# A change to a kernel

A Trainium2 kernel in Tile for eight cores. Each change is traced through the code before it is run; then its result is given, and at the end why.

## The inputs

From the reference program:

~~~python
D_MODEL = 2048
BATCH = 1
SEQ = 256
DEPTH = 1
MEM_LEN = 256
D_ATTN = D_MODEL // 2
D_POOL = D_MODEL - D_ATTN
DIFF_HEAD_DIM = 128
N_DIFF_HEADS = D_ATTN // (2 * DIFF_HEAD_DIM)
D_IN = 3 * D_ATTN + D_POOL
POOL_WINDOWS = (2, 4, 8, 16)
N_POOL_GROUPS = len(POOL_WINDOWS)
POOL_GROUP_DIM = D_POOL // N_POOL_GROUPS
N_XATTN_HEADS = 4
XATTN_HEAD_DIM = D_MODEL // N_XATTN_HEADS
D_FF = -(-8 * D_MODEL // (3 * 256)) * 256
Q_BLOCK = 128
EPS = 1e-6
NEG_INF = -1e30
kernel_name = "hymba_diffattn_pool_hybrid"
_drawn_inputs = setup_float32
def setup_float32(seed: int = 0) -> dict:
    key = jax.random.key(0)
    ks = jax.random.split(key, 24)
    def nrm(k, shape, s):
        return jax.random.normal(k, shape, jnp.float32) * s
    def gain(k, shape):
        return 1.0 + 0.02 * jax.random.normal(k, shape, jnp.float32)
    return {
        "x": nrm(ks[0], (BATCH, SEQ, D_MODEL), 1.0),
        "mem": nrm(ks[1], (BATCH, MEM_LEN, D_MODEL), 1.0),
        "norm_mix": gain(ks[2], (DEPTH, D_MODEL)),
        "w_in": nrm(ks[3], (DEPTH, D_MODEL, D_IN), D_MODEL ** -0.5),
        "lambda_q1": nrm(ks[4], (DEPTH, DIFF_HEAD_DIM), 0.1),
        "lambda_k1": nrm(ks[5], (DEPTH, DIFF_HEAD_DIM), 0.1),
        "lambda_q2": nrm(ks[6], (DEPTH, DIFF_HEAD_DIM), 0.1),
        "lambda_k2": nrm(ks[7], (DEPTH, DIFF_HEAD_DIM), 0.1),
        "subln": gain(ks[8], (DEPTH, 2 * DIFF_HEAD_DIM)),
        "pool_w": nrm(ks[9], (DEPTH, N_POOL_GROUPS, POOL_GROUP_DIM, POOL_GROUP_DIM), POOL_GROUP_DIM ** -0.5),
        "pool_scale": gain(ks[10], (DEPTH, D_POOL)),
        "w_o": nrm(ks[11], (DEPTH, D_MODEL, D_MODEL), D_MODEL ** -0.5),
        "norm_xattn": gain(ks[12], (DEPTH, D_MODEL)),
        "norm_mem": gain(ks[13], (DEPTH, D_MODEL)),
        "wq_x": nrm(ks[14], (DEPTH, D_MODEL, D_MODEL), D_MODEL ** -0.5),
        "wkv_x": nrm(ks[15], (DEPTH, D_MODEL, 2 * D_MODEL), D_MODEL ** -0.5),
        "wo_x": nrm(ks[16], (DEPTH, D_MODEL, D_MODEL), D_MODEL ** -0.5),
        "norm_ffn": gain(ks[17], (DEPTH, D_MODEL)),
        "w_gate": nrm(ks[18], (DEPTH, D_MODEL, D_FF), D_MODEL ** -0.5),
        "w_up": nrm(ks[19], (DEPTH, D_MODEL, D_FF), D_MODEL ** -0.5),
        "w_down": nrm(ks[20], (DEPTH, D_FF, D_MODEL), D_FF ** -0.5),
        "norm_final": gain(ks[21], (D_MODEL,)),
    }
def setup_float32(seed=0):
    import zlib
    import numpy as np
    out = dict(_drawn_inputs(seed))
    spreads = {}
    factors = {'norm_mix': 2.795,
     'lambda_q1': 7.738,
     'subln': 6.254,
     'pool_scale': 5.693,
     'norm_xattn': 8.0,
     'norm_mem': 8.0,
     'norm_ffn': 4.758,
     'norm_final': 2.764}
    for name, (base, spread) in spreads.items():
        noise = np.random.default_rng([zlib.crc32(name.encode()), seed]).standard_normal(out[name].shape)
        drawn = base * np.exp(spread * noise) if base else spread * noise
        out[name] = __import__('jax').numpy.asarray(drawn.astype(out[name].dtype))
    for name, factor in factors.items():
        out[name] = (out[name] * factor).astype(out[name].dtype)
    return out
def setup_inputs():
    return {k: jnp.asarray(v).astype(jnp.bfloat16) for k, v in setup_float32(0).items()}
~~~

## The kernel

This version passes the check below. Parts that the changes do not touch are left out, as marked.

~~~python
import math
import numpy as np
import ml_dtypes
from concourse import mybir
import concourse.bass as bass
from concourse.libnrt import logical_to_physical_core_id
GROUP = [list(range(8))]
EPS = 1e-6
ALL = ("core_a", "core_b", "hbm")
AF = mybir.ActivationFunctionType
OP = mybir.AluOpType
AX = mybir.AxisListType
ET = mybir.EngineType
def input_shard_spec():
    return {
        "w_o": (None, None, ALL),
        "wo_x": (None, None, ALL),
        "w_gate": (None, None, ALL),
        "w_up": (None, None, ALL),
        "w_down": (None, None, ALL),
    }
def _consts():
# ... lines 23 to 25 left out
    for r in range(8):
# ... lines 27 to 29 left out
        for i in range(2):
# ... lines 31 to 36 left out
            A = np.where((s <= t) & (s > t - wl), 1.0 / cnt, 0.0) - (s == t)
# ... lines 38 to 41 left out
def kernel(tc, ins, outs):
    nc = tc.nc
    bf = mybir.dt.bfloat16
    f32 = mybir.dt.float32
    hf = mybir.dt.float16
    out = outs[0]
    KB = 1024
# ... lines 49 to 51 left out
    pid = nc.partition_id()
# ... lines 53 to 55 left out
    with tc.sbuf_pool(name="sb", bufs=1) as sb, tc.psum_pool(name="ps", bufs=4) as pp:
        cur = [108 * KB]
        def at(off, shape, dt, name):
            return sb.tile(shape, dt, name=name, tag=name, offset=off)
        def new(shape, dt, name):
            n = 4 if dt == f32 else 2
            for s in shape[1:]:
                n *= s
            n = (n + 31) // 32 * 32
            t = at(cur[0], shape, dt, name)
            cur[0] += n
            assert cur[0] <= 200 * KB, (name, cur[0])
            return t
        def bank(dt=f32, tag="bk"):
            return pp.tile([128, 512 if dt == f32 else 1024], dt, name="bank", tag=tag)
        def acc():
            return bank(f32, "acc")
        xt = at(0, [128, 2, 2, 1024], bf, "xt")
        xT = at(8 * KB, [128, 16, 256], hf, "xT")
        mt = at(16 * KB, [128, 2, 2, 1024], bf, "mt")
        mT = at(24 * KB, [128, 16, 256], hf, "mT")
        wi = at(32 * KB, [128, 16, 2, 256], bf, "wi")
        wkv = at(48 * KB, [128, 16, 2, 256], bf, "wkv")
        wo = at(76 * KB, [128, 16, 256], bf, "wo")
        wq = at(84 * KB, [128, 16, 256], bf, "wq")
        wox = at(92 * KB, [128, 16, 256], bf, "wox")
        E1p = new([128, 8, 256], hf, "E1p")
        E1a = new([128, 8, 256], hf, "E1a")
        E2a = new([128, 8, 256], hf, "E2a")
        E2b = new([128, 8, 256], hf, "E2b")
        E2s = new([128, 8, 4], bf, "E2s")
        E3 = [new([128, 8, 256], bf, f"E3{c}") for c in range(2)]
        E4a = new([128, 8, 256], bf, "E4a")
        E4b = new([128, 8, 256], bf, "E4b")
        E4s = new([128, 8, 4], bf, "E4s")
        E5 = [new([128, 8, 256], bf, f"E5{i}") for i in range(5)] + [new([64, 8, 256], bf, "E55")]
        E6 = [new([128, 8, w], bf, f"E6{c}") for c, w in enumerate((258, 128, 130))]
        ORA = new([128, 2, 512], hf, "ORA")
        ORB = new([128, 2, 512], hf, "ORB")
        KVr = new([128, 4, 256], hf, "KVr")
        qR = new([128, 2, 128], hf, "qR")
        cst = new([128, 258], bf, "cst")
        idt = new([128, 128], bf, "idt")
        csth = new([128, 256], hf, "csth")
        idh = new([128, 128], hf, "idh")
        mask = cst[:, 0:256]
        ident = idt[:]
# ... lines 103 to 113 left out
        small = new([128, 96], f32, "small")
        sqa = new([128, 1024], bf, "sqa")
        sqd = at(106 * KB, [128, 1024], bf, "sqd")
        diag = new([128, 2, 128], f32, "diag")
        rsB = new([128, 256], f32, "rsB")
        KVo = new([128, 4, 256], hf, "KVo")
        x1 = new([128, 2, 256], f32, "x1")
        sq2 = new([128, 2, 256], bf, "sq2")
        sc = [0]
        def col(n=1):
            c = small[:, sc[0]:sc[0] + n]
            sc[0] += n
            return c
        SYNC = mybir.DependencyInfo(mybir.DependencyClass.Sync, mybir.DependencyReason.DATA)
        V, A, G, PE = nc.vector, nc.scalar, nc.gpsimd, nc.tensor
        recv = [E1p, E1a, E2a, E2b, E2s, *E3, E4a, E4b, E4s, *E5, *E6, KVr, qR]
        x, mem = ins["x"], ins["mem"]
        V.memset(onesb[:], 1.0)
        G.affine_select(idt[:], onesb[:], [[1, 128]], OP.is_equal, 0.0, base=0, channel_multiplier=-1)
        with tc.collective(replica_groups=GROUP, shared_outs=[t[:] for t in recv] + [ORA[:, 1, :], ORB[:, 1, :]], sems=26) as cc, \
                tc.manual_schedule():
            S = list(cc.sems)
            si = [0]
            def bcast(dst, src, pat="R p f -> S p R f"):
                s = S[si[0]]
                si[0] += 1
                inc = cc.remote_dma_broadcast_einops(dst, src, remote_sem=s, repeat=pat)
                return lambda: cc.wait_inc(s, inc, acquire=[dst])
            def pairx(parts):
                ws = []
                for _ in parts:
                    ws.append(S[si[0]])
                    si[0] += 1
                for arm in tc.SwitchCoreId([ET.Pool], n=128):
                    ph = logical_to_physical_core_id(arm.logical ^ 1, arm.node_id_4)
                    for s, (dst, src) in zip(ws, parts):
                        cc.remote_dma(dst, src, remote_sem=s, pid=ph % 8, routing_id=arm.pa.rid, dma_engine_mask=0xffff)
                return [lambda s=s, dst=dst: cc.wait_inc(s, 16, acquire=[dst]) for s, (dst, src) in zip(ws, parts)]
            def ld(out_, in_, after=None, eng=nc.sync):
                i = eng.dma_start(out=out_, in_=in_)
                if after is not None:
                    tc.add_manual_dep(getattr(i, "ins", i), getattr(after, "ins", after).name, SYNC, reason="pace")
                return i
# ... lines 157 to 167 left out
            for q in range(8):
                ld(wi[:, 2 * q:2 * q + 2, :, :].rearrange("p k s c -> p (k s) c"),
                   wiv[q // 4, :, 4 * (q % 4):4 * (q % 4) + 4, bass.ds(j * 1024 + h * 256, 256)])
                if q == 4:
# ... lines 172 to 174 left out
                    ld(grow[6:8, :], ins["pool_scale"][0, bass.ds(h * 256, 256)].rearrange("(a b) -> a b", b=128))
            ld(cst[:], cdram[bass.ds(pid, 1), :, :].rearrange("a p f -> p (a f)"))
            mparts = [(t, q) for q in range(2) for t in range(2)]
            for t, q in mparts:
                ld(mt[:, q, t, :], mv[:, t, q * 1024:(q + 1) * 1024])
            ld(csth[:], hdram[bass.ds(pid, 1), :, :].rearrange("a p f -> p (a f)"))
            ld(pw[:], ins["pool_w"][0, bass.ds(h, 1), :, :].rearrange("a (t p) f -> p (a t) f", p=128))
            wkvv = ins["wkv_x"][0].rearrange("(a p b) (s c) -> a p (b s) c", a=2, p=128, s=2)
            def ld_wkv(z, after=None):
                k = 2 * z
                ld(wkv[:, k:k + 2, :, :].rearrange("p k s c -> p (k s) c"),
                   wkvv[k // 8, :, 2 * (k % 8):2 * (k % 8) + 4, bass.ds(pid * 256, 256)], after=after)
            wz = new([128, 256], bf, "wz")
            V.memset(wz[:], 0.0)
            def warm(n):
                b = bank()
                for _ in range(n):
                    PE.matmul(b[:, 0:256], wz[:, 0:128], wz[:], start=True, stop=True)
# ... lines 193 to 200 left out
            f0 = col(2)
            def rsqrt(o_, i_, by16=False, bias=0.0):
                A.activation(o_, i_, AF.Ln, bias=epsd if by16 else epsc, scale=1.0 / 256.0 if by16 else 1.0)
                return A.activation(o_, o_, AF.Exp, scale=-0.5, bias=bias)
            def ssq_piece(src, t, q, acc_, on_act):
                s_ = src[:, q, t, :]
                if on_act:
                    A.activation(sqa[:], s_, AF.Square, scale=2048.0 ** -0.5, accum_out=acc_)
                else:
                    V.scalar_tensor_tensor(sqd[:], s_, 1.0 / 2048.0, s_, OP.mult, OP.mult, accum_out=acc_)
            def rowb(rs, c=1.0):
                for t in range(2):
                    V.tensor_scalar(diag[:, t, :], ident, rs[:, t:t + 1], None, OP.mult)
                b = bank()
                for t in range(2):
                    PE.matmul(b[:, t * 128:(t + 1) * 128], ones[:], diag[:, t, :], start=True, stop=True)
                A.activation(rsB[:], b[:, 0:256], AF.Copy, scale=c)
            def xpose(src, dst, g0, q, later=False):
                b = bank(bf)
                for k in range(4):
                    for t in range(2):
                        PE.transpose(b[:, (2 * k + t) * 128:(2 * k + t + 1) * 128],
                                     src[:, q // 2, t, 4 * (q % 2) + k::8], ident)
                bv = b[:].rearrange("p (k f) -> p k f", f=256)
                def act_part():
                    for k in (2, 3):
                        A.activation(dst[:, 4 * q + k, :], bv[:, k, :], AF.Copy, scale=gT[:, g0 + 4 * q + k:g0 + 4 * q + k + 1])
                def dve_part():
                    V.tensor_tensor(dst[:, 4 * q:4 * q + 2, :], bv[:, 0:2, :],
                                    gT[:, g0 + 4 * q:g0 + 4 * q + 2].unsqueeze(2).to_broadcast([128, 2, 256]), OP.mult)
                if later:
                    return dve_part, act_part
                dve_part()
                act_part()
# ... lines 235 to 249 left out
            for k in range(16):
# ... lines 251 to 265 left out
                for t, b in ((0, b0), (1, b1)):
                    PE.matmul(b[:, 0:256], xT[:, k, t * 128:(t + 1) * 128], wi[:, k, 1, :], start=st, stop=sp)
            def sp2(ap):
                return ap.rearrange("p (t f) -> p t f", f=128)
            V.tensor_tensor(ORA[:, 0, 0:256], bq[:, 0:256], rsB[:], OP.mult)
# ... lines 271 to 275 left out
            w_b()
            wov = ins["w_o"][0].rearrange("(k p) c -> p k c", p=128)
            def ld_wo(q, after=None):
                ld(wo[:, 8 * q:8 * q + 8, :], wov[:, 8 * q:8 * q + 8, :], after=after)
            wqv = ins["wq_x"][0].rearrange("(r z p) c -> p r z c", p=128, z=2)
            wqt = wq[:].rearrange("p (r z) c -> p r z c", z=2)
            def ld_wq(z, after=None):
                ld(wqt[:, :, z, :], wqv[:, :, z, bass.ds(pid * 256, 256)], after=after)
            ld_wkv(0, after=gi)
            ld_wkv(1)
            ld_wo(1)
            ld_wkv(2)
            ld_wo(0)
            ssm, rsm = col(4), col(2)
            xpose(mt, mT, 16, 0)
            xpose(mt, mT, 16, 1)
            kvb = [acc() for _ in range(4)]
            def kv(k0, k1, which=(0, 1)):
                for k in range(k0, k1):
                    st, sp = k == 0, k == 15
                    for t in range(2 if 0 in which else 0):
                        PE.matmul(kvb[t][:, 0:256], wkv[:, k, 0, t * 128:(t + 1) * 128], mT[:, k, :], start=st, stop=sp)
                    for t in range(2 if 1 in which else 0):
                        PE.matmul(kvb[2 + t][:, 0:256], mT[:, k, t * 128:(t + 1) * 128], wkv[:, k, 1, :], start=st, stop=sp)
            P = at(100 * KB, [128, 2, 256], hf, "P")
            mx, sm, rc = col(2), col(2), col(2)
            oraf = ORA[:].rearrange("p a f -> p (a f)")
            orbf = ORB[:].rearrange("p a f -> p (a f)")
            bs = [bank(), bank()]
            xpose(mt, mT, 16, 2)
            for m in range(2):
# ... lines 307 to 322 left out
            V.reciprocal(rc[:, 0:1], sm[:, 0:1])
            V.tensor_scalar(wg0[:], P[:, 0, :], rc[:, 0:1], None, OP.mult)
            V.reciprocal(rc[:, 1:2], sm[:, 1:2])
            V.tensor_tensor(rc[:, 1:2], rc[:, 1:2], nlam, OP.mult)
            V.scalar_tensor_tensor(wgt[:], P[:, 1, :], rc[:, 1:2], wg0[:], OP.mult, OP.add)
            t3[0]()
            kv(0, 4)
            bm = bank()
            for d in range(2):
                for c in range(2):
                    PE.matmul(bm[:, d * 128:(d + 1) * 128], pw[:, c, d * 128:(d + 1) * 128], po[:, c, :], start=c == 0, stop=c == 1)
            M1 = new([128, 2, 256], hf, "M1")
            for d in range(2):
                gi = A.activation(M1[:, 0, d * 128:(d + 1) * 128], bm[:, d * 128:(d + 1) * 128], AF.Copy, scale=gT[:, 38 + d:39 + d])
            w1p = bcast(E1p[:], M1[:, 0, :])
            ld_wkv(3, after=gi)
            wT = at(102 * KB + 512, [128, 2, 128], hf, "wT")
            bt = bank(hf)
            for t in range(2):
                PE.transpose(bt[:, t * 128:(t + 1) * 128], wgt[:, t * 128:(t + 1) * 128], identh)
            V.tensor_copy(wT[:], sp2(bt[:, 0:256]))
            bo = bank()
            for d in range(2):
# ... lines 346 to 349 left out
            rsO = at(103 * KB + 512, [128, 128], f32, "rsO")
            A.activation(sqo[:], sp2(bo[:, 0:256]), AF.Square, scale=1.0 / 16.0)
            for d in range(2):
                V.tensor_scalar(og[:, d, :], bo[:, d * 128:(d + 1) * 128], gT[:, 36 + d:37 + d], None, OP.mult)
            kv(4, 5)
            bss = bank()
            for d in range(2):
                PE.matmul(bss[:, 0:128], onesb[:], sqo[:, d, :], start=d == 0, stop=d == 1)
            rsqrt(rsO[:], bss[:, 0:128], bias=l08)
            gi = V.tensor_tensor(sp2(M1[:, 1, :]), og[:], rsO[:].unsqueeze(1).to_broadcast([128, 2, 128]), OP.mult)
            w1a = bcast(E1a[:], M1[:, 1, :])
            w1p()
            w1a()
            ld_wkv(4, after=gi)
            ld_wkv(5)
            ld_wq(0)
            kv(5, 6)
            for q in range(2):
                ssq_piece(mt, 0, q, ssm[:, 2 * q:2 * q + 1], True)
                ssq_piece(mt, 1, q, ssm[:, 2 * q + 1:2 * q + 2], False)
            V.tensor_tensor(ssm[:, 0:2], ssm[:, 0:2], ssm[:, 2:4], OP.add)
            rsqrt(rsm, ssm[:, 0:2], True)
            M2 = new([128, 2, 256], hf, "M2")
            hl2 = new([128, 4], bf, "hl2")
# ... lines 374 to 376 left out
            def ssqs(sq_, hl, Es):
                bq2 = bank()
                for t in range(2):
                    for c in range(2):
                        PE.matmul(bq2[:, t:t + 1], sq_[:, c, t * 128:(t + 1) * 128], o2048[:], start=c == 0, stop=c == 1)
                V.tensor_copy(hl[:, 0:2], bq2[:, 0:2])
                gi = V.tensor_tensor(hl[:, 2:4], bq2[:, 0:2], hl[:, 0:2], OP.subtract)
                return bcast(Es[:], hl[:]), gi
# ... lines 385 to 394 left out
            for ct in range(2):
                cs = slice(ct * 128, (ct + 1) * 128)
                for hh in range(4):
                    for d in range(2):
                        PE.matmul(bb[ct][:, 0:256], wo[:, 2 * hh + d, cs], E1av[:, 4 * hh + d:4 * hh + d + 3:2, :], start=False, stop=hh == 3 and d == 1)
                gi = V.tensor_scalar(M2[:, ct, :], bb[ct][:, 0:256], gT[:, 32 + ct:33 + ct], None, OP.mult)
                A.activation(sq2[:, ct, :], bb[ct][:, 0:256], AF.Square)
                ws.append(bcast((E2a, E2b)[ct][:], M2[:, ct, :]))
            kv(6, 7)
            w, gi = ssqs(sq2, hl2, E2s)
            ws.append(w)
            for ct in range(2):
                A.copy(x1[:, ct, :], bb[ct][:, 0:256])
                V.tensor_scalar(x1g[:, ct, :], x1[:, ct, :], gT[:, 34 + ct:35 + ct], None, OP.mult)
            kv(7, 12)
            rowb(rsm)
            for w in ws:
                w()
            ld_wq(1, after=gi)
            for z in range(6, 8):
                ld_wkv(z)
            woxv = ins["wo_x"][0].rearrange("(r z p) c -> p r z c", p=128, z=2)
            woxt = wox[:].rearrange("p (r z) c -> p r z c", z=2)
            def ld_wox(q, after=None):
                ld(woxt[:, :, q, :], woxv[:, :, q, :], after=after)
            ld_wox(0)
            ld_wox(1)
            def rstd(E, by16):
                ss, rs = col(2), col(2)
                V.reduce_sum(ss, E[:].rearrange("p r (l t) -> p t l r", l=2), AX.XY)
                rsqrt(rs, ss, by16)
                return rs
            qL = at(8 * KB, [128, 2, 128], hf, "qL")
# ... lines 428 to 437 left out
            (w_q,) = pairx([(qR[:], qS[:])])
            rs2 = rstd(E2s, True)
            scl, scl2 = col(1), col(1)
            V.tensor_scalar(scl, rs2[:, 0:1], f0[:, 0:1], 512.0 ** -0.5, OP.mult, OP.mult)
            V.tensor_scalar(scl2, rs2[:, 1:2], f0[:, 1:2], 512.0 ** -0.5, OP.mult, OP.mult)
            V.tensor_tensor(scl, scl, scl2, OP.add)
            kv(12, 16, (0,))
            for t in range(2):
                gi = V.tensor_tensor(KVo[:, t, :], kvb[t][:, 0:256], rsB[:], OP.mult)
            (w_k,) = pairx([(KVr[:, 0:2, :], KVo[:, 0:2, :])])
            kv(12, 16, (1,))
            for t in range(2):
                gi = A.activation(KVo[:, 2 + t, :], kvb[2 + t][:, 0:256], AF.Copy, scale=rsm[:, t:t + 1])
            (w_v,) = pairx([(KVr[:, 2:4, :], KVo[:, 2:4, :])])
            w_q()
            w_k()
            w_v()
            gu = [at((32 + 16 * i) * KB, [128, 2, 16, 256], bf, f"gu{i}") for i in range(3)]
            gv = ins["w_gate"][0].rearrange("(r z p) c -> p r z c", p=128, z=2)
            uv = ins["w_up"][0].rearrange("(r z p) c -> p r z c", p=128, z=2)
            def ld_gu(i, k, up, after=None):
                c0 = (0, 256, 448)[i]
                ld(gu[i][:, up, :, :].rearrange("p (r z) c -> p r z c", z=2)[:, :, k, :], (uv if up else gv)[:, :, k, c0:c0 + 256], after=after)
            ld_gu(0, 0, 0, after=gi)
            bS = bank()
            for d in range(4):
                kk = KVo[:, d, :] if d < 2 else KVr[:, d - 2, :]
                qq = qL[:, d, :] if d < 2 else qR[:, d - 2, :]
                PE.matmul(bS[:, 0:256], qq, kk, start=d == 0, stop=d == 3)
            mx2, sm2 = col(1), col(1)
            V.reduce_max(mx2, bS[:, 0:256], AX.X)
            V.tensor_scalar(mx2, mx2, scl, -1.0, OP.mult, OP.mult)
            px = at(13 * KB, [128, 256], hf, "px")
            pn = at(13 * KB + 512, [128, 256], hf, "pn")
            A.activation(px[:], bS[:, 0:256], AF.Exp, bias=mx2, scale=scl, accum_out=sm2)
            V.reciprocal(sm2, sm2)
            V.tensor_scalar(pn[:], px[:], sm2, None, OP.mult)
            warm(9)
            bt3 = bank(hf)
            for t in range(2):
                PE.transpose(bt3[:, t * 128:(t + 1) * 128], pn[:, t * 128:(t + 1) * 128], identh)
            pT = at(14 * KB, [128, 2, 128], hf, "pT")
            V.tensor_copy(pT[:], sp2(bt3[:, 0:256]))
            M3 = at(15 * KB, [128, 2, 2, 128], bf, "M3")
            ws = []
            for c in range(2):
                b = bank()
                for s, Vt in ((0, KVo), (1, KVr)):
                    for t in range(2):
                        PE.matmul(b[:, s * 128:(s + 1) * 128], Vt[:, 2 + t, c * 128:(c + 1) * 128], pT[:, t, :], start=t == 0, stop=t == 1)
                gi = V.tensor_copy(M3[:, c, :, :], sp2(b[:, 0:256])) if c == 0 else A.copy(M3[:, c, :, :], sp2(b[:, 0:256]))
                ws.append(bcast(E3[c][:], M3[:, c, :, :].rearrange("p a f -> p (a f)")))
            for w in ws:
                w()
            ld_gu(0, 1, 0, after=gi)
            ld_gu(0, 0, 1)
            x2 = at(84 * KB, [128, 2, 256], f32, "x2")
            x2b = at(86 * KB, [128, 2, 256], bf, "x2b")
            M4 = at(87 * KB, [128, 2, 256], bf, "M4")
            hl4 = new([128, 4], bf, "hl4")
            E3v = [E[:].rearrange("p r (s f) -> p (r s) f", s=2) for E in E3]
            warm(18)
            b4 = [bank(), bank()]
            for c, ct, hs in ((0, 0, (0, 1, 2, 3)), (0, 1, (0, 1)), (1, 0, (0, 1, 2, 3)), (0, 1, (2, 3)), (1, 1, (0, 1, 2, 3))):
                cs = slice(ct * 128, (ct + 1) * 128)
                for hh in hs:
                    for jj in range(2):
                        rhs = E3v[c][:, 4 * hh:4 * hh + 4:3, :] if jj == 0 else E3v[c][:, 4 * hh + 1:4 * hh + 3, :]
                        PE.matmul(b4[ct][:, 0:256], wox[:, 4 * hh + 2 * jj + c, cs], rhs,
                                  start=c == 0 and hh == 0 and jj == 0, stop=c == 1 and hh == 3 and jj == 1)
            ws = []
            for ct in range(2):
                gi = V.scalar_tensor_tensor(M4[:, ct, :], b4[ct][:, 0:256], gT[:, 34 + ct:35 + ct], x1g[:, ct, :], OP.mult, OP.add)
                ws.append(bcast((E4a, E4b)[ct][:], M4[:, ct, :]))
            for ct in range(2):
                V.tensor_tensor(x2[:, ct, :], b4[ct][:, 0:256], x1[:, ct, :], OP.add)
                A.activation(sq2[:, ct, :], x2[:, ct, :], AF.Square)
            warm(10)
            w, gs_ = ssqs(sq2, hl4, E4s)
            ws.append(w)
            warm(6)
            for ct in range(2):
                A.copy(x2b[:, ct, :], x2[:, ct, :])
            for w in ws:
                w()
            ld_gu(0, 1, 1, after=gi)
            for i in (1, 2):
                for up in range(2):
                    for k in range(2):
                        ld_gu(i, k, up, after=gs_)
            wd = at(0, [128, 5, 8, 256], bf, "wd")
            wdl = at(20 * KB, [64, 8, 256], bf, "wdl")
            wdv = ins["w_down"][0].rearrange("(R f) c -> R f c", f=704)
            for i in range(5):
                ld(wd[:, i, :, :], wdv[:, i * 128:(i + 1) * 128, :].rearrange("R p c -> p R c"))
            ld(wdl[:], wdv[:, 640:704, :].rearrange("R p c -> p R c"))
            ld(gF[:], ins["norm_final"][bass.ds(pid * 256, 256)].unsqueeze(0).to_broadcast([128, 256]))
# ... lines 535 to 539 left out
            def hidden(i, bg, bu, n=128):
                z = i % 2
                V.tensor_tensor(gs[0:n, z, :], bg, rsB[0:n, :], OP.mult)
                A.activation(sg[0:n, z, :], gs[0:n, z, :], AF.Silu)
                V.tensor_tensor(us[0:n, z, :], bu, rsB[128 - n:128, :], OP.mult)
                V.tensor_tensor(hid[0:n, i, :], us[0:n, z, :], sg[0:n, z, :], OP.mult)
                bcast(E5[i][:], hid[0:n, i, :])()
            def prj(b, ws_, c):
                for r in range(8):
                    PE.matmul(b[:, 0:256], ws_(2 * r + c), E4[c][:, r, 0:256], start=c == 0 and r == 0, stop=c == 1 and r == 7)
            def wsel(q, up, c0):
                return lambda k: gu[q][:, up, k, c0:c0 + 128]
            for q in range(2):
# ... lines 553 to 573 left out
                prj(bl2, lambda k: gc[:, k, :], c)
            hidden(5, bl2[0:64, 0:256], bl2[64:128, 0:256], 64)
            A.preload_act_table_set("natural_log_exp_and_others")
            parts = [(0, 0, 256), (1, 0, 128), (1, 128, 256)]
            by = [bank() for _ in parts]
            def down(n, i):
                t, c0, c1 = parts[n]
                for r in range(8):
                    w = wd[:, i, r, c0:c1] if i < 5 else wdl[:, r, c0:c1]
                    PE.matmul(by[n][:, 0:c1 - c0], E5[i][:, r, t * 128:(t + 1) * 128], w, start=False, stop=i == 5 and r == 7)
            for n, (t, c0, c1) in enumerate(parts):
                for ct in range(c0 // 128, c1 // 128):
                    PE.matmul(by[n][:, ct * 128 - c0:(ct + 1) * 128 - c0], x2b[:, ct, t * 128:(t + 1) * 128], ident, start=ct * 128 == c0, stop=False)
            for i in range(4):
                for n in range(3):
                    down(n, i)
            M6 = [at(82 * KB + 544 * n, [128, c1 - c0 + 2 * (n != 1)], bf, f"M6{n}") for n, (t, c0, c1) in enumerate(parts)]
            yo = at(92 * KB, [128, 2, 8, 256], bf, "yo")
            p6 = col(4)
            ws = []
            for n, (t, c0, c1) in enumerate(parts):
                down(n, 4)
                down(n, 5)
                w = c1 - c0
                V.tensor_tensor(M6[n][:, 0:w], by[n][:, 0:w], gF[:, c0:c1], OP.mult)
                A.activation(sqa[:, 0:w], by[n][:, 0:w], AF.Square, scale=2048.0 ** -0.5, accum_out=p6[:, n:n + 1])
                if n != 1:
                    tot = p6[:, n:n + 1]
                    if n == 2:
                        V.tensor_tensor(p6[:, 3:4], p6[:, 1:2], p6[:, 2:3], OP.add)
                        tot = p6[:, 3:4]
                    V.tensor_copy(M6[n][:, w:w + 1], tot)
                    V.tensor_tensor(M6[n][:, w + 1:w + 2], tot, M6[n][:, w:w + 1], OP.subtract)
                ws.append(bcast(E6[n][:], M6[n][:]))
            for t in range(2):
                ws.pop(0)()
                if t == 1:
                    ws.pop(0)()
                E = E6[0] if t == 0 else E6[2]
                w = 256 if t == 0 else 128
                ss = col(1)
                V.reduce_sum(ss, E[:, :, w:w + 2], AX.XY)
                rsqrt(ss, ss)
                for hh in range(2):
                    rs_ = slice(4 * hh, 4 * hh + 4)
                    if t == 0:
                        V.tensor_scalar(yo[:, t, rs_, :], E[:, rs_, 0:256], ss, None, OP.mult)
                    else:
                        if hh == 1:
                            A.activation(yo[:, t, rs_, 0:128], E6[1][:, rs_, :], AF.Copy, scale=ss)
                        else:
                            V.tensor_scalar(yo[:, t, rs_, 0:128], E6[1][:, rs_, :], ss, None, OP.mult)
                        V.tensor_scalar(yo[:, t, rs_, 128:256], E[:, rs_, 0:128], ss, None, OP.mult)
        for t in range(2):
            for hh in range(2):
                (nc.sync if hh == 0 or t == 0 else nc.scalar).dma_start(out=out[0, t * 128:(t + 1) * 128, hh * 1024:(hh + 1) * 1024], in_=yo[:, t, 4 * hh:4 * hh + 4, :].rearrange("p r f -> p (r f)"))
~~~

## The check

Each version is built for the chip and then run in the instruction-level simulator with its race detector on. The run must end, and the outputs must be finite and agree with the reference within bounds. A version can fail by a data race, a semaphore race, a deadlock, NaN or inf, wrong values, a read of memory that it has not written, or a refusal by the build. The simulator fills memory that was never written with NaN and refuses most reads of bytes that still belong to an earlier tile. Tile gives a tile its slot at its first write; tiles of one tag take their slots in the order in which the code first writes them, while other ready work may be reordered; a deadlock over slots is found when the kernel is built.

## Change 1, to the kernel above

~~~diff
--- before.py
+++ after.py
@@ -75,7 +75,8 @@
         mt = at(16 * KB, [128, 2, 2, 1024], bf, "mt")
         mT = at(24 * KB, [128, 16, 256], hf, "mT")
         wi = at(32 * KB, [128, 16, 2, 256], bf, "wi")
-        wkv = at(48 * KB, [128, 16, 2, 256], bf, "wkv")
+        wk = at(48 * KB, [128, 16, 256], bf, "wk")
+        wv = at(56 * KB, [128, 16, 256], bf, "wv")
         wo = at(76 * KB, [128, 16, 256], bf, "wo")
         wq = at(84 * KB, [128, 16, 256], bf, "wq")
         wox = at(92 * KB, [128, 16, 256], bf, "wox")
@@ -89,10 +90,11 @@
         E4b = new([128, 8, 256], bf, "E4b")
         E4s = new([128, 8, 4], bf, "E4s")
         E5 = [new([128, 8, 256], bf, f"E5{i}") for i in range(5)] + [new([64, 8, 256], bf, "E55")]
-        E6 = [new([128, 8, w], bf, f"E6{c}") for c, w in enumerate((258, 128, 130))]
+        E6 = [new([128, 8, w], bf, f"E6{c}") for c, w in enumerate((258, 130, 130))]
         ORA = new([128, 2, 512], hf, "ORA")
         ORB = new([128, 2, 512], hf, "ORB")
-        KVr = new([128, 4, 256], hf, "KVr")
+        Kr = new([128, 2, 256], hf, "Kr")
+        PTr = new([128, 2, 128], hf, "PTr")
         qR = new([128, 2, 128], hf, "qR")
         cst = new([128, 258], bf, "cst")
         idt = new([128, 128], bf, "idt")
@@ -116,7 +118,6 @@
         sqd = at(106 * KB, [128, 1024], bf, "sqd")
         diag = new([128, 2, 128], f32, "diag")
         rsB = new([128, 256], f32, "rsB")
-        KVo = new([128, 4, 256], hf, "KVo")
         x1 = new([128, 2, 256], f32, "x1")
         sq2 = new([128, 2, 256], bf, "sq2")
         sc = [0]
@@ -126,7 +127,7 @@
             return c
         SYNC = mybir.DependencyInfo(mybir.DependencyClass.Sync, mybir.DependencyReason.DATA)
         V, A, G, PE = nc.vector, nc.scalar, nc.gpsimd, nc.tensor
-        recv = [E1p, E1a, E2a, E2b, E2s, *E3, E4a, E4b, E4s, *E5, *E6, KVr, qR]
+        recv = [E1p, E1a, E2a, E2b, E2s, *E3, E4a, E4b, E4s, *E5, *E6, Kr, qR, PTr]
         x, mem = ins["x"], ins["mem"]
         V.memset(onesb[:], 1.0)
         G.affine_select(idt[:], onesb[:], [[1, 128]], OP.is_equal, 0.0, base=0, channel_multiplier=-1)
@@ -179,11 +180,9 @@
                 ld(mt[:, q, t, :], mv[:, t, q * 1024:(q + 1) * 1024])
             ld(csth[:], hdram[bass.ds(pid, 1), :, :].rearrange("a p f -> p (a f)"))
             ld(pw[:], ins["pool_w"][0, bass.ds(h, 1), :, :].rearrange("a (t p) f -> p (a t) f", p=128))
-            wkvv = ins["wkv_x"][0].rearrange("(a p b) (s c) -> a p (b s) c", a=2, p=128, s=2)
-            def ld_wkv(z, after=None):
-                k = 2 * z
-                ld(wkv[:, k:k + 2, :, :].rearrange("p k s c -> p (k s) c"),
-                   wkvv[k // 8, :, 2 * (k % 8):2 * (k % 8) + 4, bass.ds(pid * 256, 256)], after=after)
+            wkvv = ins["wkv_x"][0].rearrange("(a p b) (s c) -> a p b s c", a=2, p=128, s=2)
+            def ld_kv(s, k, n, after=None):
+                ld((wk, wv)[s][:, k:k + n, :], wkvv[k // 8, :, k % 8:k % 8 + n, s, bass.ds(pid * 256, 256)], after=after)
             wz = new([128, 256], bf, "wz")
             V.memset(wz[:], 0.0)
             def warm(n):
@@ -279,24 +278,24 @@
                 ld(wo[:, 8 * q:8 * q + 8, :], wov[:, 8 * q:8 * q + 8, :], after=after)
             wqv = ins["wq_x"][0].rearrange("(r z p) c -> p r z c", p=128, z=2)
             wqt = wq[:].rearrange("p (r z) c -> p r z c", z=2)
-            def ld_wq(z, after=None):
-                ld(wqt[:, :, z, :], wqv[:, :, z, bass.ds(pid * 256, 256)], after=after)
-            ld_wkv(0, after=gi)
-            ld_wkv(1)
+            def ld_wq(z, r0, r1, after=None):
+                ld(wqt[:, r0:r1, z, :], wqv[:, r0:r1, z, bass.ds(pid * 256, 256)], after=after)
+            ld_kv(0, 0, 8, after=gi)
             ld_wo(1)
-            ld_wkv(2)
+            ld_kv(0, 8, 8)
             ld_wo(0)
             ssm, rsm = col(4), col(2)
             xpose(mt, mT, 16, 0)
             xpose(mt, mT, 16, 1)
             kvb = [acc() for _ in range(4)]
-            def kv(k0, k1, which=(0, 1)):
+            def proj_k(k0, k1):
                 for k in range(k0, k1):
-                    st, sp = k == 0, k == 15
-                    for t in range(2 if 0 in which else 0):
-                        PE.matmul(kvb[t][:, 0:256], wkv[:, k, 0, t * 128:(t + 1) * 128], mT[:, k, :], start=st, stop=sp)
-                    for t in range(2 if 1 in which else 0):
-                        PE.matmul(kvb[2 + t][:, 0:256], mT[:, k, t * 128:(t + 1) * 128], wkv[:, k, 1, :], start=st, stop=sp)
+                    for t in range(2):
+                        PE.matmul(kvb[t][:, 0:256], wk[:, k, t * 128:(t + 1) * 128], mT[:, k, :], start=k == 0, stop=k == 15)
+            def proj_v(k0, k1):
+                for k in range(k0, k1):
+                    for t in range(2):
+                        PE.matmul(kvb[2 + t][:, 0:256], mT[:, k, t * 128:(t + 1) * 128], wv[:, k, :], start=k == 0, stop=k == 15)
             P = at(100 * KB, [128, 2, 256], hf, "P")
             mx, sm, rc = col(2), col(2), col(2)
             oraf = ORA[:].rearrange("p a f -> p (a f)")
@@ -326,7 +325,7 @@
             V.tensor_tensor(rc[:, 1:2], rc[:, 1:2], nlam, OP.mult)
             V.scalar_tensor_tensor(wgt[:], P[:, 1, :], rc[:, 1:2], wg0[:], OP.mult, OP.add)
             t3[0]()
-            kv(0, 4)
+            proj_k(0, 8)
             bm = bank()
             for d in range(2):
                 for c in range(2):
@@ -335,7 +334,7 @@
             for d in range(2):
                 gi = A.activation(M1[:, 0, d * 128:(d + 1) * 128], bm[:, d * 128:(d + 1) * 128], AF.Copy, scale=gT[:, 38 + d:39 + d])
             w1p = bcast(E1p[:], M1[:, 0, :])
-            ld_wkv(3, after=gi)
+            ld_wq(0, 0, 4, after=gi)
             wT = at(102 * KB + 512, [128, 2, 128], hf, "wT")
             bt = bank(hf)
             for t in range(2):
@@ -351,7 +350,7 @@
             A.activation(sqo[:], sp2(bo[:, 0:256]), AF.Square, scale=1.0 / 16.0)
             for d in range(2):
                 V.tensor_scalar(og[:, d, :], bo[:, d * 128:(d + 1) * 128], gT[:, 36 + d:37 + d], None, OP.mult)
-            kv(4, 5)
+            proj_k(8, 10)
             bss = bank()
             for d in range(2):
                 PE.matmul(bss[:, 0:128], onesb[:], sqo[:, d, :], start=d == 0, stop=d == 1)
@@ -360,10 +359,10 @@
             w1a = bcast(E1a[:], M1[:, 1, :])
             w1p()
             w1a()
-            ld_wkv(4, after=gi)
-            ld_wkv(5)
-            ld_wq(0)
-            kv(5, 6)
+            ld_wq(0, 4, 8, after=gi)
+            ld_wq(1, 0, 4)
+            ld_wq(1, 4, 8)
+            proj_k(10, 12)
             for q in range(2):
                 ssq_piece(mt, 0, q, ssm[:, 2 * q:2 * q + 1], True)
                 ssq_piece(mt, 1, q, ssm[:, 2 * q + 1:2 * q + 2], False)
@@ -400,25 +399,25 @@
                 gi = V.tensor_scalar(M2[:, ct, :], bb[ct][:, 0:256], gT[:, 32 + ct:33 + ct], None, OP.mult)
                 A.activation(sq2[:, ct, :], bb[ct][:, 0:256], AF.Square)
                 ws.append(bcast((E2a, E2b)[ct][:], M2[:, ct, :]))
-            kv(6, 7)
+            proj_k(12, 16)
             w, gi = ssqs(sq2, hl2, E2s)
             ws.append(w)
             for ct in range(2):
                 A.copy(x1[:, ct, :], bb[ct][:, 0:256])
                 V.tensor_scalar(x1g[:, ct, :], x1[:, ct, :], gT[:, 34 + ct:35 + ct], None, OP.mult)
-            kv(7, 12)
             rowb(rsm)
+            Ko = new([128, 2, 256], hf, "Ko")
+            for t in range(2):
+                V.tensor_tensor(Ko[:, t, :], kvb[t][:, 0:256], rsB[:], OP.mult)
+            (w_k,) = pairx([(Kr[:], Ko[:])])
             for w in ws:
                 w()
-            ld_wq(1, after=gi)
-            for z in range(6, 8):
-                ld_wkv(z)
+            for k in range(0, 16, 4):
+                ld_kv(1, k, 4, after=gi if k == 0 else None)
             woxv = ins["wo_x"][0].rearrange("(r z p) c -> p r z c", p=128, z=2)
             woxt = wox[:].rearrange("p (r z) c -> p r z c", z=2)
             def ld_wox(q, after=None):
                 ld(woxt[:, :, q, :], woxv[:, :, q, :], after=after)
-            ld_wox(0)
-            ld_wox(1)
             def rstd(E, by16):
                 ss, rs = col(2), col(2)
                 V.reduce_sum(ss, E[:].rearrange("p r (l t) -> p t l r", l=2), AX.XY)
@@ -441,27 +440,20 @@
             V.tensor_scalar(scl, rs2[:, 0:1], f0[:, 0:1], 512.0 ** -0.5, OP.mult, OP.mult)
             V.tensor_scalar(scl2, rs2[:, 1:2], f0[:, 1:2], 512.0 ** -0.5, OP.mult, OP.mult)
             V.tensor_tensor(scl, scl, scl2, OP.add)
-            kv(12, 16, (0,))
-            for t in range(2):
-                gi = V.tensor_tensor(KVo[:, t, :], kvb[t][:, 0:256], rsB[:], OP.mult)
-            (w_k,) = pairx([(KVr[:, 0:2, :], KVo[:, 0:2, :])])
-            kv(12, 16, (1,))
-            for t in range(2):
-                gi = A.activation(KVo[:, 2 + t, :], kvb[2 + t][:, 0:256], AF.Copy, scale=rsm[:, t:t + 1])
-            (w_v,) = pairx([(KVr[:, 2:4, :], KVo[:, 2:4, :])])
+            ld_wox(0, after=gi)
+            ld_wox(1)
+            proj_v(0, 5)
+            w_k()
             w_q()
-            w_k()
-            w_v()
             gu = [at((32 + 16 * i) * KB, [128, 2, 16, 256], bf, f"gu{i}") for i in range(3)]
             gv = ins["w_gate"][0].rearrange("(r z p) c -> p r z c", p=128, z=2)
             uv = ins["w_up"][0].rearrange("(r z p) c -> p r z c", p=128, z=2)
             def ld_gu(i, k, up, after=None):
                 c0 = (0, 256, 448)[i]
                 ld(gu[i][:, up, :, :].rearrange("p (r z) c -> p r z c", z=2)[:, :, k, :], (uv if up else gv)[:, :, k, c0:c0 + 256], after=after)
-            ld_gu(0, 0, 0, after=gi)
             bS = bank()
             for d in range(4):
-                kk = KVo[:, d, :] if d < 2 else KVr[:, d - 2, :]
+                kk = Ko[:, d, :] if d < 2 else Kr[:, d - 2, :]
                 qq = qL[:, d, :] if d < 2 else qR[:, d - 2, :]
                 PE.matmul(bS[:, 0:256], qq, kk, start=d == 0, stop=d == 3)
             mx2, sm2 = col(1), col(1)
@@ -472,39 +464,51 @@
             A.activation(px[:], bS[:, 0:256], AF.Exp, bias=mx2, scale=scl, accum_out=sm2)
             V.reciprocal(sm2, sm2)
             V.tensor_scalar(pn[:], px[:], sm2, None, OP.mult)
-            warm(9)
+            proj_v(5, 13)
             bt3 = bank(hf)
             for t in range(2):
                 PE.transpose(bt3[:, t * 128:(t + 1) * 128], pn[:, t * 128:(t + 1) * 128], identh)
             pT = at(14 * KB, [128, 2, 128], hf, "pT")
-            V.tensor_copy(pT[:], sp2(bt3[:, 0:256]))
+            gi = V.tensor_copy(pT[:], sp2(bt3[:, 0:256]))
+            (w_p,) = pairx([(PTr[:], pT[:])])
+            ld_gu(0, 0, 0, after=gi)
+            proj_v(13, 16)
+            Vo = new([128, 2, 256], hf, "Vo")
+            A.activation(Vo[:, 0, :], kvb[2][:, 0:256], AF.Copy, scale=rsm[:, 0:1])
+            V.tensor_scalar(Vo[:, 1, :], kvb[3][:, 0:256], rsm[:, 1:2], None, OP.mult)
             M3 = at(15 * KB, [128, 2, 2, 128], bf, "M3")
+            b3 = [bank(), bank()]
+            for s, pt in ((0, pT), (1, PTr)):
+                if s == 1:
+                    w_p()
+                for c in range(2):
+                    for t in range(2):
+                        PE.matmul(b3[c][:, s * 128:(s + 1) * 128], Vo[:, t, c * 128:(c + 1) * 128], pt[:, t, :], start=s == 0 and t == 0, stop=s == 1 and t == 1)
             ws = []
+            V.tensor_copy(M3[:, 0, 0, :], b3[0][:, 0:128])
+            A.copy(M3[:, 1, 0, :], b3[1][:, 0:128])
+            V.tensor_copy(M3[:, 0, 1, :], b3[0][:, 128:256])
+            gi = A.copy(M3[:, 1, 1, :], b3[1][:, 128:256])
             for c in range(2):
-                b = bank()
-                for s, Vt in ((0, KVo), (1, KVr)):
-                    for t in range(2):
-                        PE.matmul(b[:, s * 128:(s + 1) * 128], Vt[:, 2 + t, c * 128:(c + 1) * 128], pT[:, t, :], start=t == 0, stop=t == 1)
-                gi = V.tensor_copy(M3[:, c, :, :], sp2(b[:, 0:256])) if c == 0 else A.copy(M3[:, c, :, :], sp2(b[:, 0:256]))
                 ws.append(bcast(E3[c][:], M3[:, c, :, :].rearrange("p a f -> p (a f)")))
             for w in ws:
                 w()
             ld_gu(0, 1, 0, after=gi)
-            ld_gu(0, 0, 1)
             x2 = at(84 * KB, [128, 2, 256], f32, "x2")
             x2b = at(86 * KB, [128, 2, 256], bf, "x2b")
             M4 = at(87 * KB, [128, 2, 256], bf, "M4")
             hl4 = new([128, 4], bf, "hl4")
-            E3v = [E[:].rearrange("p r (s f) -> p (r s) f", s=2) for E in E3]
             warm(18)
             b4 = [bank(), bank()]
-            for c, ct, hs in ((0, 0, (0, 1, 2, 3)), (0, 1, (0, 1)), (1, 0, (0, 1, 2, 3)), (0, 1, (2, 3)), (1, 1, (0, 1, 2, 3))):
-                cs = slice(ct * 128, (ct + 1) * 128)
-                for hh in hs:
-                    for jj in range(2):
-                        rhs = E3v[c][:, 4 * hh:4 * hh + 4:3, :] if jj == 0 else E3v[c][:, 4 * hh + 1:4 * hh + 3, :]
-                        PE.matmul(b4[ct][:, 0:256], wox[:, 4 * hh + 2 * jj + c, cs], rhs,
-                                  start=c == 0 and hh == 0 and jj == 0, stop=c == 1 and hh == 3 and jj == 1)
+            for c, ct, r0, r1 in ((0, 0, 0, 8), (0, 1, 0, 4), (1, 0, 0, 8), (0, 1, 4, 8), (1, 1, 0, 8)):
+                for r in range(r0, r1):
+                    w, E = wox[:, 2 * r + c, ct * 128:(ct + 1) * 128], E3[c]
+                    st, sp = c == 0 and r == 0, c == 1 and r == 7
+                    if r % 2 == 0:
+                        PE.matmul(b4[ct][:, 0:256], w, E[:, r, :], start=st, stop=sp)
+                    else:
+                        PE.matmul(b4[ct][:, 0:128], w, E[:, r, 128:256], start=st, stop=False)
+                        PE.matmul(b4[ct][:, 128:256], w, E[:, r, 0:128], start=False, stop=sp)
             ws = []
             for ct in range(2):
                 gi = V.scalar_tensor_tensor(M4[:, ct, :], b4[ct][:, 0:256], gT[:, 34 + ct:35 + ct], x1g[:, ct, :], OP.mult, OP.add)
@@ -515,16 +519,21 @@
             warm(10)
             w, gs_ = ssqs(sq2, hl4, E4s)
             ws.append(w)
-            warm(6)
             for ct in range(2):
                 A.copy(x2b[:, ct, :], x2[:, ct, :])
+            parts = [(0, 0, 256), (1, 0, 128), (1, 128, 256)]
+            by = [bank() for _ in parts]
+            for n, (t, c0, c1) in enumerate(parts):
+                for ct in range(c0 // 128, c1 // 128):
+                    PE.matmul(by[n][:, ct * 128 - c0:(ct + 1) * 128 - c0], x2b[:, ct, t * 128:(t + 1) * 128], ident, start=ct * 128 == c0, stop=False)
             for w in ws:
                 w()
-            ld_gu(0, 1, 1, after=gi)
+            ld_gu(0, 0, 1, after=gs_)
+            ld_gu(0, 1, 1)
             for i in (1, 2):
                 for up in range(2):
                     for k in range(2):
-                        ld_gu(i, k, up, after=gs_)
+                        ld_gu(i, k, up)
             wd = at(0, [128, 5, 8, 256], bf, "wd")
             wdl = at(20 * KB, [64, 8, 256], bf, "wdl")
             wdv = ins["w_down"][0].rearrange("(R f) c -> R f c", f=704)
@@ -574,20 +583,15 @@
                 prj(bl2, lambda k: gc[:, k, :], c)
             hidden(5, bl2[0:64, 0:256], bl2[64:128, 0:256], 64)
             A.preload_act_table_set("natural_log_exp_and_others")
-            parts = [(0, 0, 256), (1, 0, 128), (1, 128, 256)]
-            by = [bank() for _ in parts]
             def down(n, i):
                 t, c0, c1 = parts[n]
                 for r in range(8):
                     w = wd[:, i, r, c0:c1] if i < 5 else wdl[:, r, c0:c1]
                     PE.matmul(by[n][:, 0:c1 - c0], E5[i][:, r, t * 128:(t + 1) * 128], w, start=False, stop=i == 5 and r == 7)
-            for n, (t, c0, c1) in enumerate(parts):
-                for ct in range(c0 // 128, c1 // 128):
-                    PE.matmul(by[n][:, ct * 128 - c0:(ct + 1) * 128 - c0], x2b[:, ct, t * 128:(t + 1) * 128], ident, start=ct * 128 == c0, stop=False)
             for i in range(4):
                 for n in range(3):
                     down(n, i)
-            M6 = [at(82 * KB + 544 * n, [128, c1 - c0 + 2 * (n != 1)], bf, f"M6{n}") for n, (t, c0, c1) in enumerate(parts)]
+            M6 = [at(82 * KB + 544 * n, [128, c1 - c0 + 2], bf, f"M6{n}") for n, (t, c0, c1) in enumerate(parts)]
             yo = at(92 * KB, [128, 2, 8, 256], bf, "yo")
             p6 = col(4)
             ws = []
@@ -596,34 +600,30 @@
                 down(n, 5)
                 w = c1 - c0
                 V.tensor_tensor(M6[n][:, 0:w], by[n][:, 0:w], gF[:, c0:c1], OP.mult)
-                A.activation(sqa[:, 0:w], by[n][:, 0:w], AF.Square, scale=2048.0 ** -0.5, accum_out=p6[:, n:n + 1])
-                if n != 1:
-                    tot = p6[:, n:n + 1]
-                    if n == 2:
-                        V.tensor_tensor(p6[:, 3:4], p6[:, 1:2], p6[:, 2:3], OP.add)
-                        tot = p6[:, 3:4]
+                tot = M6[n][:, w:w + 1] if n == 2 else p6[:, n:n + 1]
+                A.activation(sqa[:, 0:w], by[n][:, 0:w], AF.Square, scale=2048.0 ** -0.5, accum_out=tot)
+                if n < 2:
                     V.tensor_copy(M6[n][:, w:w + 1], tot)
                     V.tensor_tensor(M6[n][:, w + 1:w + 2], tot, M6[n][:, w:w + 1], OP.subtract)
+                else:
+                    V.memset(M6[n][:, w + 1:w + 2], 0.0)
                 ws.append(bcast(E6[n][:], M6[n][:]))
-            for t in range(2):
-                ws.pop(0)()
-                if t == 1:
-                    ws.pop(0)()
-                E = E6[0] if t == 0 else E6[2]
-                w = 256 if t == 0 else 128
-                ss = col(1)
-                V.reduce_sum(ss, E[:, :, w:w + 2], AX.XY)
-                rsqrt(ss, ss)
-                for hh in range(2):
-                    rs_ = slice(4 * hh, 4 * hh + 4)
-                    if t == 0:
-                        V.tensor_scalar(yo[:, t, rs_, :], E[:, rs_, 0:256], ss, None, OP.mult)
-                    else:
-                        if hh == 1:
-                            A.activation(yo[:, t, rs_, 0:128], E6[1][:, rs_, :], AF.Copy, scale=ss)
-                        else:
-                            V.tensor_scalar(yo[:, t, rs_, 0:128], E6[1][:, rs_, :], ss, None, OP.mult)
-                        V.tensor_scalar(yo[:, t, rs_, 128:256], E[:, rs_, 0:128], ss, None, OP.mult)
-        for t in range(2):
+            ssy = col(3)
+            ws[0]()
+            V.reduce_sum(ssy[:, 0:1], E6[0][:, :, 256:258], AX.XY)
+            rsqrt(ssy[:, 0:1], ssy[:, 0:1])
             for hh in range(2):
-                (nc.sync if hh == 0 or t == 0 else nc.scalar).dma_start(out=out[0, t * 128:(t + 1) * 128, hh * 1024:(hh + 1) * 1024], in_=yo[:, t, 4 * hh:4 * hh + 4, :].rearrange("p r f -> p (r f)"))
+                rs_ = slice(4 * hh, 4 * hh + 4)
+                V.tensor_scalar(yo[:, 0, rs_, :], E6[0][:, rs_, 0:256], ssy[:, 0:1], None, OP.mult)
+            ws[1]()
+            V.reduce_sum(ssy[:, 1:2], E6[1][:, :, 128:130], AX.XY)
+            V.tensor_scalar(ssy[:, 1:2], ssy[:, 1:2], EPS, None, OP.add)
+            ws[2]()
+            V.reduce_sum(ssy[:, 2:3], E6[2][:, :, 128:129], AX.XY)
+            A.activation(ssy[:, 2:3], ssy[:, 2:3], AF.Ln, bias=ssy[:, 1:2])
+            A.activation(ssy[:, 2:3], ssy[:, 2:3], AF.Exp, scale=-0.5)
+            for p, r0, r1 in ((0, 0, 3), (1, 0, 3), (0, 3, 5), (1, 3, 8)):
+                V.tensor_scalar(yo[:, 1, r0:r1, 128 * p:128 * p + 128], E6[1 + p][:, r0:r1, 0:128], ssy[:, 2:3], None, OP.mult)
+            A.activation(yo[:, 1, 5:8, 0:128], E6[1][:, 5:8, 0:128], AF.Copy, scale=ssy[:, 2:3])
+        for t, r0, r1, eng in ((0, 0, 4, nc.sync), (0, 4, 8, nc.sync), (1, 0, 3, nc.sync), (1, 3, 8, nc.scalar)):
+            eng.dma_start(out=out[0, t * 128:(t + 1) * 128, r0 * 256:r1 * 256], in_=yo[:, t, r0:r1, :].rearrange("p r f -> p (r f)"))
~~~

### Trace

1. Hunks in diff order.
 - `wkv` is split into `wk` (48 KB) and `wv` (56 KB). `E6[1]` widens to 130. `KVr`/`KVo` go; `Kr`, `PTr`, `Ko`, `Vo` come.
 - `ld_kv` replaces `ld_wkv`, `ld_wq` takes a row range, and `proj_k`/`proj_v` replace `kv`.
 - K is projected early and exchanged before the E2 waits. V is projected late and never exchanged; `pT` is exchanged into `PTr` instead.
 - M3 is built from two banks `b3`. The `wox` product is re-indexed by `r`.
 - `by` (three "bk" banks) and its residual matmuls move ahead of the FFN.
 - The last norm is regrouped, `accum_out` of part 2 goes straight into `M6[2]`, and the output DMAs are re-cut.

2. Space. From `new`, `KVr` and `KVo` free 2048 B each. `Kr` takes 1024, `PTr` 512, `Ko` 1024, `Vo` 1024, and `E6[1]` grows from 2048 to 2080 B. The net is −480 B, so the assert at 200 KB is no nearer. `wk` fills 48–56 KB and `wv` 56–64 KB, exactly the old `wkv`. `M6` pieces are 516, 260 and 260 B at a pitch of 544, below 84 KB.

3. Weight indices. `ld_kv(0, 0, 8)` reads `wkvv[0, :, 0:8, 0, ...]` and `ld_kv(0, 8, 8)` reads `wkvv[1, :, 0:8, 0, ...]`. For V, k = 0, 4, 8, 12 give a = 0, 0, 1, 1 and b = 0:4, 4:8, 0:4, 4:8. That is the k order of the old `(b s)` view, so the rows still match `mT`. The four `ld_wq` calls cover z = 0, 1 with r 0:4 and 4:8; all are queued before q is formed.

4. Is every `mT` row written before its new, earlier reader? `proj_k(0, 8)` needs groups q = 0, 1 and `proj_k(8, 12)` needs q = 2; all three `xpose` calls are printed earlier. `proj_k(12, 16)` needs group 3. `t3[0]()` is its first half; the creation of `t3` and the call of its second half are in lines left out. The old first reader of rows 12–15 came after lines 428–437, so only a call placed there would now be late. The printed lines do not show it.

5. The acc slots. `kvb[0]` and `kvb[1]` are first written by `proj_k(0, 8)`, `kvb[2]` and `kvb[3]` only by `proj_v(0, 5)`. In the old code all four were held from `kv(0, 4)` to the KVo copies, so no other acc tile could be first written between. Tag order stays intact. `start=k == 0` and `stop=k == 15` are met once each over 0–5, 5–13, 13–16.

6. K exchange. `rowb(rsm)` writes `rsB`, then `Ko` uses it at once, then `pairx` sends. The E2 sends come before the waits, and the q send follows `w()`. Both cores of a pair issue the same order, so no wait precedes the send it needs. The semaphore count is unchanged: three `pairx` parts (k, q, p) for the old three (q, k, v).

7. Does exchanging probabilities keep the meaning? `Vo[:, t, :]` is 128 mem rows × 256 local dims, scaled by `rsm[t]` as before. `lhsT=Vo[:, t, c*128...]` with `pt[:, t, :]` gives dims × queries. s = 0 is this core's query half, s = 1 the peer's. The old rhs `4*hh:4*hh+4:3` took r = 2hh, s = 0 and r = 2hh+1, s = 1, so an even core owns half 0. In the new product an even `r` holds [half 0, half 1] and is used whole; an odd `r` holds [half 1, half 0], and `E[:, r, 128:256]` goes to columns 0:128. The weight row 2r + c equals 4hh + 2jj + c. Mapping correct.

8. PSUM bits. In `b3[c]`, start is set only at s = 0, t = 0, which clears the whole bank. Columns 128:256 are first written by s = 1, t = 0 with clear bits, so they overwrite, and t = 1 adds. The Trainium skill states exactly this for groups on disjoint columns. `b4[ct]` starts with a full 256-column write at r = 0, so both halves have bits set before r = 1 adds. `stop` is set there only on the matmul into the second half; on hardware, the skill says, `last_mm` has no observable effect. VectorE reads `b3[0]` while ScalarE reads `b3[1]`: separate banks. `kvb[2]` and `kvb[3]` likewise.

9. `PTr` is written by the peer, and `w_p()` acquires it before the s = 1 matmuls. The send of `pT` precedes that wait. `M3` quarters are all four written before the broadcasts. `Kr` is acquired by `w_k()` before `bS`.

10. Do the three early `by` banks starve tag "bk" (4 slots)? First writes run b4[0], b4[1], warm, bq2, by0, by1, by2. The `by` matmuls need `x2b`, by which time b4 has been read in order by M4 and x2, and the warm bank has no reader. So `by` gets its slots and one "bk" slot remains, enough for a `rowb`. After that the slots stay held until `down(n, 5)`. The gate and up banks of the FFN loop are in lines 553–573, left out. Were they "bk", two live at once could not both get a slot; were they "acc", four slots are free once `kvb` is read. The printed lines do not decide it.

11. `by` contents: by[0] starts at ct = 0, and ct = 1 overwrites clear bits; `down` later adds with start=False. No other matmul can enter those banks while the tiles live. Same arithmetic as before, earlier in time. `parts` is now set earlier; no printed line rebinds it before `down`.

12. The last norm. n = 0: hi/lo in 256:258. n = 1: hi/lo in 128:130 of the wider tile. n = 2: `accum_out=M6[2][:, 128:129]` is bf16, and a memset fills column 129, so the broadcast carries no unwritten bytes. Is a bf16 accumulator output legal? The skill says the accumulator adds fp32 results and that operands may be bf16 or fp32; it gives no dtype rule for that output. Some risk of a builder check remains. The rounding is about 2^-9 of half a sum of squares, which is small. `Ln(ss2 + (ss1 + EPS))` then `Exp(-0.5 ·)` is the same rstd.

13. `yo[:, 1]`: p = 0 covers r 0:3, 3:5 on VectorE and 5:8 on ScalarE; p = 1 covers 0:3 and 3:8. The DMAs cut at r = 3 and at 4 for t = 0. Complete.

14. Load reuse. `gu0` at 32–48 KB follows `wi`, long read. `gu1` covers `wk`/`wv` after `proj_v(13, 16)`; its loads queue behind the one tied to `gs_`. `wd` at 0–20 KB covers pT and M3, whose sends are done by the E3 waits or tracked as reads.

15. Weighing. No printed line shows a fault. The riskiest new accesses are the long-held `by` slots, followed by the bf16 accumulator output; the new E3/`PTr` path is closed by `w_p()` and the odd-`r` half swap. The expected result is a pass, with a slot deadlock or a builder refusal as the leftover risks.

Verdict before the run: it passes the check (chance of passing: 66 in 100).

### Result

The version was refused by the build.

~~~text
ValueError: Not accumulating in float32! This might be a precision bug. Fix or silence `with nc.allow_low_precision(reason=...):`
~~~

## Trying a fix

Step 12 named this risk: for part 2, `tot` is the bf16 column `M6[2][:, 128:129]`, likely the "Not accumulating in float32!" output. Every other printed accumulator target is float32. The repair must accumulate in `p6[:, 2:3]`, then copy it into `M6[2]` before the broadcast.

~~~diff
--- before.py
+++ after.py
@@ -601,8 +601,8 @@
                 w = c1 - c0
                 V.tensor_tensor(M6[n][:, 0:w], by[n][:, 0:w], gF[:, c0:c1], OP.mult)
-                tot = M6[n][:, w:w + 1] if n == 2 else p6[:, n:n + 1]
+                tot = p6[:, n:n + 1]
                 A.activation(sqa[:, 0:w], by[n][:, 0:w], AF.Square, scale=2048.0 ** -0.5, accum_out=tot)
+                V.tensor_copy(M6[n][:, w:w + 1], tot)
                 if n < 2:
-                    V.tensor_copy(M6[n][:, w:w + 1], tot)
                     V.tensor_tensor(M6[n][:, w + 1:w + 2], tot, M6[n][:, w:w + 1], OP.subtract)
                 else:
~~~

All three sums now land in float32 `p6`, whose four columns already exist, so no space or semaphore is added. The copy fills column 128 of `M6[2]` and the memset column 129 before the send. Rounding one partial sum to bf16 shifts the final scale by well under one percent. The refusal may have hidden a later fault: the early `by` slots against the left-out FFN banks remain the main risk, but a pass is more likely. Chance of passing: 73 in 100.

The patched version passed the check.

The run confirms that a float32 accumulator for part 2 cures the refusal for the check; it was not run on a chip. No exchange is given up, and part 2 still sends one bf16 value and a zero. "The repair must accumulate in `p6[:, 2:3]`" is too narrow: any free float32 column would serve. The early `by` slots, the main risk in the forecast, brought no refusal.

## Why change 1 failed

The rule is the builder's and comes from the message: the `accum_out` of an `A.activation` needs a float32 destination unless low precision is explicitly allowed. Before the change, every part accumulated in a column of `p6`, cut from the f32 tile `small`, and only the finished sum was copied to bf16.

On a chip. The build refuses this version, so no program exists and nothing reaches a chip.

The trace in hindsight. Step 12 reached the line, named the operand `M6[2][:, 128:129]`, noted it as bf16 and asked whether it was legal. It then left the question open and argued that the rounding is small, which is beside the point for a dtype check. The contrast was printed: `bf` in the `M6` line against the f32 `small` behind `p6`. The rule itself appears only in the message, since the check's list says no more than "a refusal by the build".

Step 15 ranked this access below the `by` slots. Its statement that no printed line shows a fault was false, because the line that sets `tot` was printed. Step 10's slot suspicion produced no refusal in the patched version, which keeps the early `by` banks.

Step 14 gave two grounds for reusing the bytes of `M3`: its sends are "done by the E3 waits or tracked as reads". Only the second can carry the reuse. `cc.wait_inc` covers arrivals at this core and holds later uses of `E3`; it does not show that this core's own source has been read for every receiver.

To carry over. When a change redirects the `accum_out` of an `A.activation`, look up the declared dtype of the new destination for every loop trip: a bf16 tile there is refused by the builder unless low precision is explicitly allowed, however small the rounding would be.
